# A change to a kernel

A Trainium2 kernel in raw Bass. Each change is traced through the code before it is run; then its result is given, and at the end why.

## The inputs

From the reference program:

~~~python
D_MODEL = 1024
BATCH = 1
SEQ = 256
DEPTH = 2
N_MIXERS = 2
N_META = 16
D_FF = 2816
CONV_WIDTH = 3
HEAD_DIM = 64
V_DIM = 2 * HEAD_DIM
N_HEADS = D_MODEL // (2 * HEAD_DIM)
ROT_DIM = HEAD_DIM // 4
ROPE_THETA = 500000.0
Q_BLOCK = 128
FRONT_PAD = Q_BLOCK - N_META
N_CONV_LAYERS = (DEPTH + N_MIXERS - 1) // N_MIXERS
N_ATTN_LAYERS = DEPTH // N_MIXERS
NORM_EPS = 1e-6
SUBLN_EPS = 1e-5
NEG_INF = -1e30
DEPTH_2 = 1
HEAD_DIM_2 = 128
DSA_HEADS = 4
MOBA_HEADS = 4
IDX_HEADS = 8
IDX_DIM = 64
DSA_TOPK_MAX = 256
MOBA_BLOCK = 256
MOBA_TOPK = 3
D_FF_2 = -(-8 * D_MODEL // 768) * 256
ROPE_THETA_2 = 10000.0
EPS = 1e-6
NEG = -1e30
DSA_Q_BLOCK = 128
MOBA_Q_BLOCK = 32
DSA_W = DSA_HEADS * HEAD_DIM_2
MOBA_W = MOBA_HEADS * HEAD_DIM_2
IN_SIZES = (DSA_W, DSA_W, DSA_W, IDX_HEADS * IDX_DIM, IDX_DIM, IDX_HEADS,
            MOBA_W, MOBA_W, MOBA_W, D_MODEL, D_MODEL)
IN_W = sum(IN_SIZES)
N_MOD = 6
_drawn_inputs = setup_inputs
def setup_inputs(seed=0):
    out = dict(first_inputs(seed))
    for name, value in second_inputs(seed + 1).items():
        if name != "x":
            out[name + "_2"] = value
    return out
def setup_inputs(seed=0):
    import zlib
    import numpy as np
    out = dict(_drawn_inputs(seed))
    spreads = {}
    factors = {'attn_subln_g': 4.648,
     'ln_ffn2': 3.121,
     'b_mod_2': 3.16,
     'g_mix_norm_2': 8.0,
     'g_ffn_norm_2': 6.875,
     'g_q_dsa_2': 8.0,
     'g_k_dsa_2': 8.0,
     'g_q_moba_2': 8.0,
     'g_k_moba_2': 8.0}
    for name, (base, spread) in spreads.items():
        noise = np.random.default_rng([zlib.crc32(name.encode()), seed]).standard_normal(out[name].shape)
        drawn = base * np.exp(spread * noise) if base else spread * noise
        out[name] = __import__('jax').numpy.asarray(drawn.astype(out[name].dtype))
    for name, factor in factors.items():
        out[name] = (out[name] * factor).astype(out[name].dtype)
    return out
~~~

## The kernel

This version passes the check below. Parts that the changes do not touch are left out, as marked.

~~~python
import math
from contextlib import ExitStack
import numpy as np
import concourse.bass as bass
from concourse import mybir
F32, F32R, BF16 = mybir.dt.float32, mybir.dt.float32r, mybir.dt.bfloat16
ACT = mybir.ActivationFunctionType
ALU = mybir.AluOpType
AX = mybir.AxisListType
P = 128
D = 1024
KT = D // P
SEQ, META = 256, 16
TOK = SEQ + META
# ... lines 15 to 18 left out
GROUP = 4
# ... lines 20 to 48 left out
class Stage:
    def __init__(self, plan, name, units, tiles, tokens, k_outer, quad_banks=False, tail=False):
        self.name, self.units, self.tiles, self.T = name, units, tiles, tokens
        self.cols = SEQ + 2 if name == "gate_up" and plan["u"] > N_SHIFTED else tokens
        self.u0, self.t0 = plan["u"], plan["t"]
# ... lines 54 to 66 left out
        for n in range(units):
# ... lines 68 to 80 left out
            if last:
                done += 8 if k_outer else GROUP
# ... lines 83 to 86 left out
    def evicted(self, t):
        return t - self.e_shift
    def tile(self, g):
        if self.name != "w_in":
            return self.t0 + GROUP * g
        return self.t0 + GROUP * (g + 1 if g == 0 else g + 1 - ROW_GROUPS)
    def bank(self, t):
        first = 2 * GROUP if self.name == "w_in" else GROUP
        return (t - self.t0) % 4 if self.quad and t >= self.t0 + first else (t + self.shift) % 8
def build(nc, w_units, mod_units, x_in, vectors, constants, tables2, out):
    ctx = ExitStack()
    with ctx:
# ... lines 99 to 107 left out
        for layer in range(2):
# ... lines 109 to 115 left out
            else:
                stage("qkv", "qkv", 12, 24, TOK, False, True)
# ... lines 118 to 121 left out
        plan["shift"] = GROUP
# ... lines 123 to 131 left out
        for key, n_silu, n_event, n_tiles, x in (
                (("up", 0), 11, 11, FT, 8), ("conv_in", 0, 4, 8, 8), (("up", 1), 11, 11, FT, 8),
                (("up", 2), 11, 11, FT, 8), ("qkv", 0, 4, 8, 8), (("up", 3), 11, 11, FT, 8),
# ... lines 135 to 155 left out
        qk1 = at("qk1", free1 + 4 * TOK * 4, [P, 2, 4, TOK])
# ... lines 157 to 160 left out
        KB = 1024
# ... lines 162 to 168 left out
        gates = at("gates", 32 * KB, [P, 16, SEQ])
# ... lines 170 to 226 left out
        ps = ctx.enter_context(nc.psum_tensor("ps", [P, 8, 512], F32))
# ... lines 228 to 233 left out
        S = {n: sem(n) for n in (
            "hi_ready", "lo_ready", "hi_piece", "lo_piece", "eps_ready", "warm_ready", "warmed", "weights_used", "tile_done", "tile_evicted",
# ... lines 236 to 254 left out
        QK_GROUP, V_GROUP = (0, 2, 3, 5), (1, 4)
        ROW_BANKS = ((0, 1), (2, 3))
        ROW_V, ROW_QK = (0, 3), (1, 2, 4, 5)
        ROW_GAIN, ROW_ROOTS = (2, 3, 0, 1), (0, 1, 3, 4)
        def end_of(st):
            return st.u0 + st.units
# ... lines 261 to 268 left out
        def _(sp):
# ... lines 270 to 274 left out
            first_row = stages["w_in"].u0 + FIRST_ROW
# ... lines 276 to 289 left out
        def _(gp):
# ... lines 291 to 294 left out
            for u in range(MOD_UNITS):
# ... lines 296 to 299 left out
                if u == 3 * MOD_PER:
                    gp.wait_ge(S["x_ready"], X0["qkv"] + 1)
# ... lines 302 to 311 left out
        def _(pe):
            c = Count()
            def three_pass(dst, slot, col, hi, lo, start, stop):
                wh, wl = w_hi[:, slot, col:col + P], w_lo[:, slot, col:col + P]
                pe.matmul(dst, wh, hi, start=start, stop=False)
                pe.matmul(dst, wh, lo, start=False, stop=False)
                return pe.matmul(dst, wl, hi, start=False, stop=stop)
            def hi_passes(dst, slot, col, hi):
                pe.matmul(dst, w_hi[:, slot, col:col + P], hi, start=True, stop=False)
                pe.matmul(dst, w_lo[:, slot, col:col + P], hi, start=False, stop=False)
            def wait_bank(st, t, shift=0):
                n = st.evicted(t - (3 if st.quad else 7))
                if t < st.t0 + 8:
                    if st.after_tail:
                        return
                    if st.first_fresh:
                        n = st.evicted(st.t0)
                elif st.name == "w_in" and t < st.t0 + 3 * GROUP:
                    m = t - st.t0 - 2 * GROUP
                    rows_free(ROW_GROUPS - 2 + m // 2, m % 2)
                    return
                pe.wait_ge(S["tile_evicted"], n + shift)
# ... lines 334 to 342 left out
            def group(st, g, xs, i=0, x_base=None, bank_busy=None, between=None, halves=(0, 1)):
                for half in halves:
                    u = st.u0 + 2 * g + half + (1 if st.name == "w_in" else 0)
                    in_pieces = st.u0 == 0 and g == 0 and half == 0
                    if not in_pieces:
                        pe.wait_ge(S["lo_ready"], u + 1 + 4 * i)
                    for kk in range(4):
                        k = 4 * half + kk
                        hi_first = x_base is not None and k == 0 and st.u0 > 0
                        if hi_first:
                            pe.wait_ge(S["x_hi_ready"], x_base + 1)
                            for m in range(GROUP):
# ... lines 355 to 363 left out
                        if hi_first:
                            for m in range(GROUP):
# ... lines 366 to 368 left out
                        for m in range(0 if not hi_first else GROUP, GROUP):
# ... lines 370 to 374 left out
                            ins = three_pass(ps[:, st.bank(t), 0:st.cols], u % RING, (kk * GROUP + m) * P,
# ... lines 376 to 383 left out
            def paired(st, g, xs, bank_busy=None, between=None, halves=(0, 1)):
                for half in halves:
                    u = st.u0 + 2 * g + half + (1 if st.name == "w_in" else 0)
                    pe.wait_ge(S["lo_ready"], u + 1)
                    for n in range(8):
                        kk, pair = n % 4, n // 4
                        k = 4 * half + kk
                        for m in (2 * pair, 2 * pair + 1):
# ... lines 392 to 396 left out
                            ins = three_pass(ps[:, st.bank(t), 0:st.cols], u % RING, (kk * GROUP + m) * P,
# ... lines 398 to 405 left out
            def slab(st, xs, a_base, n, kk, tiles):
                u, k = st.u0 + n, 2 * n + kk
# ... lines 408 to 412 left out
            def k_outer(st, xs, a_base, done=(), done_units=0, busy=None):
                for n in range(st.units):
                    u = st.u0 + n
# ... lines 416 to 486 left out
            def group_0(st, x_base, part=None):
# ... lines 488 to 493 left out
                if st.u0 == 0:
# ... lines 495 to 502 left out
                group_0(st, x_base, part)
                spread(st.T, bank)
                c.up("rstd_kept")
                group(st, 1, (x_hi, x_lo), bank_busy=lambda m: wait_side(part, m))
            def gate_up(n, x_base, part=None):
                st = stages["up", n]
                first_groups(st, x_base, part)
                with pe.Fori(0, 4) as i:
                    group(st, 2, (x_hi, x_lo), i)
                    group(st, 3, (x_hi, x_lo), i)
                group(st, 10, (x_hi, x_lo))
            pe.wait_ge(S["warm_ready"], 1)
            for n in range(WARM):
                ins = pe.matmul(ps[:, 0, 0:TOK], ident_b[:, :], mask[:, :], start=True, stop=True)
            ins.then_inc(S["warmed"], 1)
            gate_up(0, 0)
            k_outer(stages["down", 0], (a_hi, a_lo), A0["up", 0])
            conv = stages["conv_in"]
            stats(stages["down", 0], conv)
            first_groups(conv, X0["conv_in"], 0)
            with pe.Fori(0, 2) as i:
                group(conv, 2, (x_hi, x_lo), i)
                group(conv, 3, (x_hi, x_lo), i)
            k_outer(stages["conv_out"], (a_hi, a_lo), A0["conv_in"])
            stats(stages["conv_out"], stages["up", 1])
            gate_up(1, X0["up", 1])
            k_outer(stages["down", 1], (a_hi, a_lo), A0["up", 1])
            stats(stages["down", 1], stages["up", 2])
            gate_up(2, X0["up", 2], 1)
            k_outer(stages["down", 2], (a_hi, a_lo), A0["up", 2])
            qkv = stages["qkv"]
            stats(stages["down", 2], qkv)
            def bank7_free():
                for name, n in (("v_stored", c.now("turned")), ("rotation_read", c.now("rotated")),
                                ("head_std", c.now("head_sums")), ("act_in_ready", I0["qkv"] + c.now("head_spread"))):
                    if n:
                        pe.wait_ge(S[name], n)
            def turn(g, w):
                at_token = (0, META, META + P)[w]
                bank7_free()
                pe.wait_ge(S["tile_evicted"], qkv.evicted(qkv.t0 + GROUP * (V_GROUP[g] + 1)))
                for m in range(4):
                    ins = pe.transpose(ps[:, 7, m * P:(m + 1) * P], v1_T[:, m, at_token:at_token + P], ident)
                ins.then_inc(S["turned"], 1)
                c.up("turned")
            def rot(g, m, bank=7):
                if g == 0 and m == 0:
                    pe.wait_ge(rope1_loaded, 32)
                if bank == 7:
# ... lines 552 to 558 stand in the diff
                g, j, qt = s // 4, s // 2 % 2, s % 2
                n = META + P * (qt + 1)
                pe.wait_ge(S["qk_ready"], 4 * g + 2 + 2 * j)
                if s:
                    pe.wait_ge(S["probs_ready"], 2 * s)
                at_q = META + P * qt
                for comp in range(2):
                    rows = slice(64 * comp, 64 * comp + 64)
                    pe.matmul(ps[:, 4 + comp, 0:n], qk1[rows, g % 2, j, at_q:at_q + P],
                              qk1[rows, g % 2, 2 + j, 0:n], start=True, stop=False)
                for comp in range(2):
                    ins = pe.matmul(ps[:, 4 + comp, n - P:n], ident_b[:, :], mask[:, TOK - P:TOK], start=False, stop=True)
                ins.then_inc(S["scored"], 1)
                c.up("scored")
            def turn_p(s):
                pe.wait_ge(S["weights_ready"], c.up("weights_ready"))
                if s:
                    pe.wait_ge(S["head_sq"], s)
                for w, at_key in enumerate((0, META, META + P)[:s % 2 + 2]):
                    ins = pe.transpose(ps[:, 6, w * P:(w + 1) * P], pair_b[:, 0, at_key:at_key + P], ident)
                ins.then_inc(S["p_turned"], 1)
                c.up("p_turned")
            def values(s):
                pe.wait_ge(S["pT_ready"], s + 1)
                n = s % 2 + 2
                pe.wait_ge(S["v_stored"], 3 * (s // 8) + n)
                for w in range(n):
                    ins = pe.matmul(ps[:, 6, 3 * P:4 * P], v1[:, w, s // 2, :], pT1[:, w, :],
                                    start=w == 0, stop=w == n - 1)
                ins.then_inc(S["pv_done"], 1)
                c.up("pv_done")
            def head_sums(squares, bank, columns=range(8), last=7):
                for n in columns:
                    ins = pe.matmul(ps[:, bank, n:n + 1], squares[:, n // 2, (n % 2) * P:(n % 2) * P + P], ones[:, 0:1],
                                    start=True, stop=True)
                if columns[-1] == last:
                    ins.then_inc(S["head_sums"], 1)
                    c.up("head_sums")
            def head_spread(heads, banks):
                pe.wait_ge(S["head_columns"], c.now("head_sums"))
                for h, bank in zip(heads, (b for b in banks for _ in range(2))):
                    for half in range(2):
                        n = 2 * h + half
                        ins = pe.matmul(ps[:, bank, (n % 4) * P:(n % 4) * P + P],
                                        head_col[:, 8 + n:9 + n].broadcast_to([P, P]), ident, start=True, stop=True)
                ins.then_inc(S["head_spread"], 1)
                c.up("head_spread")
            def subln_sums(half, columns=range(8), last=7):
                bank7_free()
# ... lines 608 to 615 left out
            group_0(qkv, X0["qkv"], 2)
            spread(TOK, side_bank(qkv))
            c.up("rstd_kept")
            paired(qkv, 1, xs, bank_busy=lambda m: wait_side(2, m), between={
                1: [lambda: rot(0, 0)], 2: [lambda: rot(0, 2)], 3: [lambda: rot(0, 1)], 4: [lambda: rot(0, 3)],
                7: [lambda: scores(0)]})
            paired(qkv, 2, xs, between={
# ... lines 623 to 628 left out
            paired(qkv, 3, xs, between={
# ... lines 630 to 633 left out
            paired(qkv, 4, xs, between={
# ... lines 635 to 640 left out
            paired(qkv, 5, xs, between={
# ... lines 642 to 653 left out
            def early_slab(k):
                pe.wait_ge(S["tile_evicted"], attn_out.evicted(attn_out.t0))
                slab(attn_out, a_in, A0["qkv"], k // 2, k % 2, early)
            def late_tile(i):
# ... lines 658 to 664 left out
                else:
                    pe.wait_ge(S["act_in_ready"], I0["qkv"] + 4)
                for k in range(6):
                    u = attn_out.u0 + k // 2
# ... lines 669 to 672 left out
            def last_unit():
                u = attn_out.u0 + 3
                pe.wait_ge(S["lo_ready"], u + 1)
                for m in range(8):
                    for k in (6, 7):
                        if m == 0:
                            pe.wait_ge(S["a_ready"], A0["qkv"] + k + 1)
# ... lines 680 to 722 left out
            def small_group():
                u = w_in.u0
# ... lines 725 to 742 left out
            def key_and_weights():
                pe.wait_ge(S["tile_evicted"], w_in.evicted(w_in.t0 + GROUP))
# ... lines 745 to 754 left out
            def rotate_qi(r):
                pe.wait_ge(S["tile_evicted"], w_in.evicted(w_in.t0 + GROUP * 2))
# ... lines 757 to 769 left out
            def turn_tab(n):
                bank7_free()
                pe.wait_ge(S["tab_scaled"], n + 1)
                for comp in range(2):
                    for qt in range(2):
                        at_col = (2 * comp + qt) * P
                        ins = pe.transpose(ps[:, 7, at_col:at_col + P], gates[:, 2 * n + comp, qt * P:(qt + 1) * P], ident)
# ... lines 777 to 785 left out
            def rows(j, between):
                for half in range(2):
                    u = w_in.u0 + FIRST_ROW + 2 * j + half
# ... lines 789 to 792 left out
                    for n, (kk, qt) in enumerate(order):
                        k = 4 * half + kk
                        wh, wl = (w[:, u % RING, 4 * P * kk:4 * P * (kk + 1)] for w in (w_hi, w_lo))
                        if k == 0 and j == 0:
                            pe.wait_ge(S["tile_evicted"], w_in.evicted(w_in.t0 + GROUP))
# ... lines 798 to 803 left out
                        dst = ps[:, ROW_BANKS[j % 2][qt], :]
                        xh, xl = (x[:, k, qt * P:(qt + 1) * P] for x in (x_hi, x_lo))
                        pe.matmul(dst, xh, wh, start=k == 0, stop=False)
                        pe.matmul(dst, xl, wh, start=False, stop=False)
                        ins = pe.matmul(dst, xh, wl, start=False, stop=k == KT - 1)
# ... lines 809 to 815 left out
            def first_gates(between):
                u = w_in.u0 + 15
                pe.wait_ge(S["lo_ready"], u + 1)
                for n in range(8):
                    k, pair = n % 4, n // 4
                    for m in (2 * pair, 2 * pair + 1):
# ... lines 822 to 824 left out
                        ins = three_pass(ps[:, w_in.bank(t), 0:SEQ], u % RING, (k * GROUP + m) * P,
# ... lines 826 to 830 left out
            def scores2(s):
                which, pair, qt = s // 4, s // 2 % 2, s % 2
# ... lines 833 to 840 left out
                for comp in range(2):
                    head = 2 * pair + comp
# ... lines 843 to 858 left out
            def values2(s):
                which, pair, n = s // 4, s // 2 % 2, s % 2 + 1
# ... lines 861 to 864 left out
                for comp in range(2):
                    for kt in range(n):
                        ins = pe.matmul(ps[:, 7, comp * P:comp * P + P], v[:, kt, 2 * pair + comp, :],
# ... lines 868 to 905 left out
        def _(dve):
# ... lines 907 to 916 left out
            def split_to(u_end):
                while nxt[0] < min(u_end, n_units):
                    if quarters[0]:
                        low_piece(4 - quarters[0])
                    else:
                        low_part(nxt[0])
                        nxt[0] += 1
# ... lines 924 to 934 left out
            def low_half():
                low_piece(2 if quarters[0] % 2 == 0 else 1)
            def bcast(row, T, n=2):
                return row[:, 0:T].unsqueeze(1).broadcast_to([P, n, T])
            def gated_eviction(n, g, i=0):
                st = stages["up", n]
                T, t, e = st.T, st.t0 + GROUP * g, E0["up", n] + g
# ... lines 942 to 947 left out
                dve.tensor_tensor(gate, ps[:, b:b + 2, 0:C], bcast(rstd, C), ALU.mult).then_inc(S["tile_evicted"], 2)
                dve.wait_ge(S["tile_done"], t + 4 + 8 * i)
                dve.tensor_tensor(up, ps[:, b + 2:b + 4, 0:C], bcast(rstd, C), ALU.mult).then_inc(S["tile_evicted"], 2)
                dve.wait_ge(S["tile_evicted"], st.evicted(t + 4) + 8 * i)
# ... lines 952 to 964 left out
            def gate_up(n):
                st = stages["up", n]
                for g in range(2):
                    split_to(st.u0 + 2 * g + 5)
                    gated_eviction(n, g)
                split_to(st.u0 + 9)
                with dve.Fori(0, 4) as i:
                    u = st.u0 + 9
# ... lines 973 to 978 left out
                nxt[0] = st.u0 + 25
# ... lines 980 to 1005 left out
            def down(n, mod_work=iter(())):
                st = stages["down", n]
                for n, u in enumerate(range(nxt[0], end_of(st) + 1)):
                    if n in (0, 1, 3, 4, 6, 7):
                        next(mod_work, None)
                    split_to(u + 1)
# ... lines 1012 to 1034 left out
            def tail(st, gain, nx, next_gain, shift=None, normed=True):
                T = st.T
                off = TOK - T
                split_to(nx.u0 + (1 if st is stages["attn_out"] else 2))
# ... lines 1039 to 1055 left out
            def update_and_prepare(T, off, gain, next_gain, shift, normed, nx, update=True, spread=None, src=None, between=None):
# ... lines 1057 to 1061 left out
                for m in range(8 + 2):
# ... lines 1063 to 1072 left out
                    if update and m < 8:
                        if normed:
                            scaled = pair_a[:, m % 2, 0:T]
                            dve.wait_ge(S["vec_chain"], n_v + m + 1)
                        else:
                            scaled = ps[:, src.bank(src.t0 + m), 0:T]
                            dve.wait_ge(S["tile_done"], src.t0 + m + 1)
                        dve.scalar_tensor_tensor(h[:, m, off:off + T], scaled, gain[:, m:m + 1], h[:, m, off:off + T],
# ... lines 1081 to 1113 left out
            def before_evictions(nx, part=None):
                split_to(nx.u0 + 4)
                root(nx.T, between=lambda: split_to(nx.u0 + 5))
# ... lines 1117 to 1122 left out
                split_to(nx.u0 + 5)
# ... lines 1124 to 1153 left out
            split_to(2)
# ... lines 1155 to 1166 left out
            split_to(3)
# ... lines 1168 to 1176 left out
            for g in range(6):
                split_to(conv.u0 + 2 * g + 5)
                t = conv.t0 + GROUP * g
                b = t % 8
                if g < 4:
                    for q, dst in enumerate((pair_a, pair_b)):
                        dve.wait_ge(S["tile_done"], t + 2 + 2 * q)
                        dve.tensor_tensor(dst[:, :, :], ps[:, b + 2 * q:b + 2 * q + 2, 0:TOK], bcast(rstd, TOK),
                                          ALU.mult).then_inc(S["tile_evicted"], 2)
                    dve.wait_ge(S["tile_evicted"], conv.evicted(t + 4))
                    chain(dve.tensor_tensor(pair_a[:, :, :], pair_a[:, :, :], pair_b[:, :, :], ALU.mult))
                    taps = [V_CONV + 8 * j + 2 * g for j in range(3)]
                    for back in range(3):
                        for m in range(2):
                            y, w = f[:, 2 * g + m, back:TOK], vec[:, taps[2 - back] + m:taps[2 - back] + m + 1]
                            if back == 0:
                                ins = dve.tensor_scalar(y, pair_a[:, m, :], w, None, ALU.mult)
                            else:
                                ins = dve.scalar_tensor_tensor(y, pair_a[:, m, 0:TOK - back], w, y, ALU.mult, ALU.add)
                            if m == 0:
                                ins.then_inc(S["vec_chain"], 1)
                                c.up("vec_chain")
                            else:
                                chain(ins)
                else:
                    for q, dst in enumerate((pair_a, pair_b)):
                        k = 4 * (g - 4) + 2 * q
                        e = E0["conv_in"] + 2 * (g - 4) + q
                        dve.wait_ge(S["tile_done"], t + 2 + 2 * q)
                        if g == 5:
                            dve.wait_ge(S["a_ready"], A0["conv_in"] + 2 * q + 2)
                        dve.tensor_tensor(dst[:, :, :], ps[:, b + 2 * q:b + 2 * q + 2, 0:TOK], bcast(rstd, TOK),
                                          ALU.mult).then_inc(S["tile_evicted"], 2)
                        dve.wait_ge(S["tile_evicted"], conv.evicted(t + 2 + 2 * q))
                        dve.tensor_tensor(dst[:, :, :], dst[:, :, :], f[:, k:k + 2, :], ALU.mult)\
                           .then_inc(S["act_in_ready"], 1)
                    for q, src in enumerate((pair_a, pair_b)):
                        k = 4 * (g - 4) + 2 * q
                        dve.wait_ge(S["a_hi_ready"], E0["conv_in"] + 2 * (g - 4) + q + 1)
                        dve.tensor_tensor(a_lo[:, k:k + 2, 0:TOK], src[:, :, :], a_hi[:, k:k + 2, 0:TOK].bitcast(F32),
                                          ALU.subtract).then_inc(S["a_ready"], 2)
            tail(stages["conv_out"], ln(0, 3), stages["up", 1], ln(0, 4))
            before_evictions(stages["up", 1])
            gate_up(1)
            down(1, mod_part(1))
            up2 = stages["up", 2]
            tail(stages["down", 1], g_out[:, 8:16], up2, ln(1, 0))
            before_evictions(up2, part=1)
            gate_up(2)
            down(2, mod_part(2))
# ... lines 1227 to 1235 stand in the diff
                        ins = dve.tensor_tensor(dst[:, m:m + 2, :], ps[:, b:b + 2, 0:T], bcast(rstd, T), ALU.mult)
# ... lines 1237 to 1243 stand in the diff
                col = small[:, s % 4, :]
                dve.wait_ge(S["scored"], s + 1)
                chain(dve.tensor_reduce(col[:, 0:2], ps[:, 4:6, 0:n], AX.X, ALU.max))
                if by is None:
                    ins = dve.tensor_scalar(col[:, 2:4], col[:, 0:2], -scale, None, ALU.mult)
                else:
                    ins = dve.scalar_tensor_tensor(col[:, 2:4], col[:, 0:2], -1.0, by, ALU.mult, ALU.mult)
                ins.then_inc(S["max_ready"], 1)
            def factors():
                s = c.now("weights_ready")
                c.up("weights_ready")
                col = small[:, s % 4, :]
                dve.wait_ge(S["probs_ready"], 2 * s + 2)
                chain(dve.reciprocal(col[:, 6:8], col[:, 4:6]))
                return col
            def peak(s):
                maxima(META + P * (s % 2 + 1), 64 ** -0.5)
            def combine(s):
                n = META + P * (s % 2 + 1)
                col = factors()
                chain(dve.tensor_scalar(pair_a[:, 1, 0:n], pair_a[:, 1, 0:n], col[:, 7:8], lam[:, 5:6], ALU.mult, ALU.mult))
                if s:
                    dve.wait_ge(S["p_turned"], s)
                dve.scalar_tensor_tensor(pair_b[:, 0, 0:n], pair_a[:, 0, 0:n], col[:, 6:7], pair_a[:, 1, 0:n],
                                         ALU.mult, ALU.subtract).then_inc(S["weights_ready"], 1)
                c.up("p_turned")
            def rope(g, m, bank=7):
                x, turned = qk1[:, g % 2, m, :], f[:, 4 + m, :]
                if g == 0 and m == 0:
                    dve.wait_ge(rope1_loaded, 32)
                dve.wait_ge(S["rotated"], c.up("rotated"))
                dve.tensor_tensor(turned, ps[:, bank, 0:TOK], sin1, ALU.mult).then_inc(S["rotation_read"], 1)
                dve.tensor_tensor(x, x, cos1, ALU.mult).then_inc(S["vec_chain"], 1)
                dve.wait_ge(S["rotation_read"], c.up("rotation_read"))
                dve.wait_ge(S["vec_chain"], c.up("vec_chain"))
                dve.tensor_tensor(x, x, turned, ALU.add).then_inc(S["qk_ready"], 1)
            def head_roots(first=0, last=7):
                dve.wait_ge(S["head_std"], c.up("head_std"))
                dve.reciprocal(head_col[:, 8 + first:9 + last], head_col[:, first:last + 1]).then_inc(S["head_columns"], 1)
            def subln(r, bank=7):
                x = o1[:, 2 * r:2 * r + 2, :].rearrange("p a n -> p (a n)")
                dve.wait_ge(S["head_spread"], c.up("head_spread"))
                dve.scalar_tensor_tensor(x, x, g_out[:, 48:49], ps[:, bank, :], ALU.mult, ALU.mult)\
                   .then_inc(S["act_in_ready"], 1)
            def subln_lo(r):
                heads = slice(2 * r, 2 * r + 2)
# ... lines 1290 to 1297 stand in the diff
            low_half()
            rope(0, 2)
            rope(0, 1)
            low_half()
            rope(0, 3)
            low_half()
            evict4(qkv, V_GROUP[0], v1_T[:, :, :], TOK, True)
            peak(0)
            low_half()
            combine(0)
            peak(1)
            low_half()
            combine(1)
# ... lines 1311 to 1320 stand in the diff
            rope(1, 2)
            rope(1, 1)
            rope(1, 3)
# ... lines 1324 to 1332 stand in the diff
            rope(2, 0)
            combine(6)
            low_half()
            peak(7)
            rope(2, 2)
            combine(7)
            rope(2, 1)
            low_half()
            rope(2, 3)
            low_half()
            dve.wait_ge(S["turned"], 3)
            evict4(qkv, V_GROUP[1], v1_T[:, :, :], TOK, True)
            peak(8)
            head_roots()
            low_half()
            combine(8)
            peak(9)
            low_half()
            combine(9)
# ... lines 1352 to 1363 stand in the diff
            peak(12)
            head_roots(0, 3)
            rope(3, 1)
            combine(12)
            low_half()
            peak(13)
            rope(3, 3)
            combine(13)
            peak(14)
            subln(2)
            combine(14)
            subln_lo(2)
            peak(15)
            low_half()
            combine(15)
            low_half()
            head_roots(4, 7)
            subln(3)
            subln_lo(3)
            tail(stages["attn_out"], ln(1, 3), stages["up", 3], ln(1, 4))
            before_evictions(stages["up", 3])
            gate_up(3)
            down(3, mod_part(3))
            w_in = stages["w_in"]
            second_gains(0)
            tail(stages["down", 3], g_out[:, 24:32], w_in, gain2[:, 0:8], shift=mod[:, 0:8])
            def rotation(dst, which, x, r=None):
                cos, sin = tab[:, 2 * which, :], tab[:, 2 * which + 1, :]
                dve.wait_ge(S["rotated"], c.up("rotated"))
                if r is None:
                    swapped = ps[:, 3, 0:SEQ]
                else:
                    x, dst = x[:, 2 * r:2 * r + 2, :], dst[:, 2 * r:2 * r + 2, :]
                    cos, sin = bcast(cos, SEQ), bcast(sin, SEQ)
                    swapped = ps[:, 7, :].rearrange("p (a n) -> p a n", a=2)
                ins = dve.tensor_tensor(dst, swapped, sin, ALU.mult)
                if r is None:
                    for qt in range(2):
                        ins = dve.tensor_scalar(wi[:, qt, :], ps[:, 3, SEQ + qt * P:SEQ + qt * P + 8], IDX_SCALE,
                                                None, ALU.mult)
                ins.then_inc(S["rotation_read"], 1)
                dve.tensor_tensor(x, x, cos, ALU.mult).then_inc(S["vec_chain"], 1)
                dve.wait_ge(S["rotation_read"], c.up("rotation_read"))
                dve.wait_ge(S["vec_chain"], c.up("vec_chain"))
                dve.tensor_tensor(x, x, dst, ALU.add).then_inc(S["roped"], 1)
                c.up("roped")
            def idx_add(r):
                qt, heads = ((0, range(8)), (1, range(4)), (1, range(4, 8)))[r]
# ... lines 1412 to 1427 left out
                    chain(dve.match_replace(x, top8[:, :], x, TAKEN))
            def select(qt):
                n = P * (qt + 1)
                x = score[:, qt, 0:n]
                chain(dve.tensor_scalar(x, x, TAKEN / 2, NEG, ALU.is_gt, ALU.mult))
                dve.tensor_tensor(sel[:, qt, 0:n], x, mask[:, META + P - P * qt:META + P - P * qt + n],
                                  ALU.add).then_inc(S["sel_ready"], 1)
            def scale_tables():
                for n in range(4):
                    dve.tensor_scalar(gates[:, 2 * n:2 * n + 2, :], tab[:, 0:2, :], vec[:, V_GQK + ROW_GAIN[n]:V_GQK + ROW_GAIN[n] + 1],
                                      None, ALU.mult).then_inc(S["tab_scaled"], 1)
            def row_roots(n, qt=None):
                first, end = (0, 8) if qt is None else (4 * qt, 4 * qt + 4)
                dve.wait_ge(S["head_std"], c.up("head_std"))
                dst = q_col[:, n // 2, :] if n % 2 == 0 else head_col[:, 8 + first:8 + end]
                dve.reciprocal(dst, head_col[:, first:end]).then_inc(S["head_columns"], 1)
            def row_rope(n, qt):
                if n % 2 == 0:
                    j = ROW_QK[n]
                    src = ps[:, ROW_BANKS[j % 2][qt], :].rearrange("p (a n) -> p a n", a=HEADS2)
                    dve.wait_ge(S["row_sums"], 2 * n + qt + 1)
                else:
                    src = row_k[:, qt, :, :]
                    dve.wait_ge(S["row_scaled"], n - 1 + qt + 1)
                dve.wait_ge(S["tab_stored"], 4)
                if n or qt:
                    dve.wait_ge(S["row_roped"], 2 * n + qt)
                straight, crossed, dst = row_parts[:, 0, :, :], row_parts[:, 1, :, :], row_out[:, qt, :, :]
                cos, sin = (bcast(row_tab[:, n, comp, qt, :], P, HEADS2) for comp in range(2))
                dve.tensor_tensor(straight, src, cos, ALU.mult).then_inc(S["vec_chain"], 1)
                dve.tensor_tensor(crossed, src, sin, ALU.mult).then_inc(S["row_products"], 1)
                dve.wait_ge(S["vec_chain"], c.up("vec_chain"))
                dve.wait_ge(S["row_products"], c.up("row_products"))
                if n:
                    dve.wait_ge(S["rows_turned"], 2 * n - 2 + qt + 1)
                half = P // 2
                dve.tensor_tensor(dst[:, :, 0:half], straight[:, :, 0:half], crossed[:, :, half:P], ALU.subtract)
                dve.tensor_tensor(dst[:, :, half:P], straight[:, :, half:P], crossed[:, :, 0:half], ALU.add)\
                   .then_inc(S["row_roped"], 1)
            def peak2(s):
                first = 4 * (s % 2) + 2 * (s // 2 % 2)
                maxima(P * (s % 2 + 1), None, q_col[:, s // 4, first:first + 2])
            def normalise(s):
                n = P * (s % 2 + 1)
                col = factors()
                dve.wait_ge(S["p_turned"], c.now("p_turned"))
                for comp in range(2):
                    ins = dve.tensor_scalar(pair_b[:, comp, 0:n], pair_a[:, comp, 0:n], col[:, 6 + comp:7 + comp],
# ... lines 1476 to 1483 stand in the diff
            dve.wait_ge(S["tile_done"], w_in.t0 + 4)
            dve.tensor_copy(ki[:, :], ps[:, 0, 0:SEQ])
            dve.tensor_copy(wi_T[:, :], ps[:, 1, 0:SEQ]).then_inc(S["tile_evicted"], 4)
            dve.wait_ge(S["tile_evicted"], w_in.evicted(w_in.t0 + 4))
            split_to(u0 + 5)
            dve.wait_ge(tables_loaded, 16)
            rotation(work1[:, 0, :], 1, ki[:, :])
            scale_tables()
            split_to(u0 + 6)
            store(0, qi)
            rotation(work1, 1, qi, 0)
            low_half()
            rotation(work1, 1, qi, 1)
            low_half()
            idx_add(0)
            low_half()
            low_half()
            idx_add(1)
            low_half()
            low_half()
            idx_add(2)
            take_best(0, TOPK // 8 - 3)
            row_rope(0, 0)
            low_half()
            row_rope(0, 1)
            low_half()
            row_roots(0)
            low_half()
            take_best(0, 3)
            low_half()
            row_roots(1, 0)
            row_rope(1, 0)
            row_roots(1, 1)
            low_half()
            row_rope(1, 1)
            low_half()
            take_best(1, 2)
            low_half()
            low_half()
            peak2(0)
            low_half()
            normalise(0)
            peak2(1)
            low_half()
            normalise(1)
            take_best(1, 1)
            peak2(2)
            low_half()
            normalise(2)
            peak2(3)
            low_half()
            normalise(3)
            row_rope(2, 0)
            low_half()
            row_rope(2, 1)
            low_half()
            row_roots(2)
            low_half()
            take_best(1, 2)
            low_half()
            row_roots(3, 0)
            row_rope(3, 0)
            row_roots(3, 1)
            low_half()
            row_rope(3, 1)
            low_half()
            take_best(1, TOPK // 8 - 5)
            for qt in range(2):
                select(qt)
            low_half()
            store(7, gates[:, 0:4, :])
            low_half()
            low_half()
            peak2(4)
            normalise(4)
            peak2(5)
            low_half()
            normalise(5)
# ... lines 1562 to 1578 stand in the diff
            dve.wait_ge(S["gate_ready"], 4)
            for m in range(0, 8, 2):
                t = dsa.t0 + m
                dve.wait_ge(S["tile_done"], t + 2)
                dve.tensor_tensor(gates[:, m:m + 2, :], ps[:, dsa.bank(t):dsa.bank(t) + 2, 0:SEQ], gates[:, m:m + 2, :],
                                  ALU.mult).then_inc(S["tile_evicted"], 2)
            split_to(end_of(moba) + 2)
            for n in range(4 + 2):
                if n < 4:
                    m = 2 * n
                    t = moba.t0 + m
                    dve.wait_ge(S["tile_done"], t + 2)
                    dve.tensor_tensor(gates[:, 8 + m:10 + m, :], ps[:, moba.bank(t):moba.bank(t) + 2, 0:SEQ], gates[:, 8 + m:10 + m, :],
                                      ALU.mult).then_inc(S["tile_evicted"], 2)
                if 1 <= n < 5:
                    m = 2 * (n - 1)
                    dve.wait_ge(S["tile_evicted"], moba.evicted(moba.t0 + m + 2))
                    dve.tensor_tensor(gates[:, m:m + 2, :], gates[:, m:m + 2, :], gates[:, 8 + m:10 + m, :],
                                      ALU.add).then_inc(S["act_in_ready"], 1)
                if n >= 2:
                    m = 2 * (n - 2)
                    dve.wait_ge(S["a_hi_ready"], E0["br"] + n - 2 + 1)
                    dve.tensor_tensor(z_lo[:, m:m + 2, :], gates[:, m:m + 2, :], z_hi[:, m:m + 2, :].bitcast(F32),
                                      ALU.subtract).then_inc(S["a_ready"], 2)
            second_gains(1)
            shift_columns(mod[:, 24:32])
            tail(w_out, mod[:, 16:24], stages["up", 4], gain2[:, 8:16], normed=False)
            before_evictions(stages["up", 4])
            gate_up(4)
            down(4)
            last = stages["down", 4]
            for m in range(8):
                dve.wait_ge(S["tile_done"], last.t0 + m + 1)
                dve.scalar_tensor_tensor(h[:, m, META:TOK], ps[:, last.bank(last.t0 + m), 0:SEQ], mod[:, 40 + m:41 + m],
                                         h[:, m, META:TOK], ALU.mult, ALU.add).then_inc(S["h_ready"], 1)
        @block.scalar
        def _(act):
            c = Count()
            nxt = [0]
            def high_part(u, i=0):
                act.wait_ge(raw_loaded[u % RING], 16 * (u // RING + 1) + 16 * i)
                if u >= RING:
                    name, n = used_by[u - RING]
                    act.wait_ge(S[name], n + (8 if name == "tile_done" else 2) * i)
                act.activation(w_hi[:, u % RING, :], raw[:, u % RING, :], ACT.Copy).then_inc(S["hi_ready"], 1)
            quarters = [0]
            def high_piece():
                u, first = nxt[0], quarters[0]
# ... lines 1627 to 1635 left out
            def split_to(u_end):
                while nxt[0] < min(u_end, n_units):
                    high_part(nxt[0])
                    nxt[0] += 1
            def gated(n, g, i=0):
                st = stages["up", n]
                T, t = st.T, st.t0 + GROUP * g
                act.wait_ge(S["tile_evicted"], st.evicted(t + 2) + 8 * i)
# ... lines 1644 to 1652 left out
            def gate_up(n):
                st = stages["up", n]
                for g in range(2):
                    split_to(st.u0 + 2 * g + 5)
                    gated(n, g)
                split_to(st.u0 + 9)
                with act.Fori(0, 4) as i:
                    u = st.u0 + 9
# ... lines 1661 to 1666 left out
                nxt[0] = st.u0 + 25
# ... lines 1668 to 1678 left out
            def tail(st, nx, next_gain, full=False, normed=True):
                T = st.T
                off = TOK - T
                split_to(nx.u0 + (1 if st is stages["attn_out"] else 2))
# ... lines 1683 to 1694 left out
            def prepare(T, off, next_gain, full, bank, hi=x_hi, update=True, split_after=None):
                for m in range(8):
# ... lines 1697 to 1702 left out
                    if m == split_after:
                        split_to(1)
# ... lines 1705 to 1710 left out
            def before_evictions(nx, bank):
                split_to(nx.u0 + 5)
# ... lines 1713 to 1739 left out
            split_to(2)
# ... lines 1741 to 1746 left out
            split_to(3)
# ... lines 1748 to 1755 left out
            for g in range(6):
                split_to(conv.u0 + 2 * g + 5)
# ... lines 1758 to 1762 left out
            up1, up2, qkv, up3, w_in = (stages["up", 1], stages["up", 2], stages["qkv"], stages["up", 3], stages["w_in"])
# ... lines 1764 to 1769 left out
            tail(stages["down", 2], qkv, ln(1, 2))
            before_evictions(qkv, side_bank(qkv))
# ... lines 1772 to 1807 left out
            def subln_hi(r):
                heads = slice(2 * r, 2 * r + 2)
                act.wait_ge(S["act_in_ready"], I0["qkv"] + r + 1)
                act.activation(a_hi_s[:, heads, :], o1[:, heads, :], ACT.Copy).then_inc(S["a_hi_ready"], 1)
            def split():
                split_to(nxt[0] + 1)
# ... lines 1814 to 1912 left out
            def store_rows(n, qt):
                dst = qkv2[("q_b", "k_b", "q_a", "k_a")[n]]
                act.wait_ge(S["rows_turned"], 2 * n + qt + 1)
                act.activation(dst[:, :, qt * P:(qt + 1) * P], ps[:, 7, :].rearrange("p (a n) -> p a n", a=HEADS2),
# ... lines 1917 to 1921 left out
            def relu(r):
# ... lines 1923 to 1925 left out
                dst = (work1, work2)[r % 2][:, :, :].rearrange("p (b a) n -> p b (a n)", b=2)
                act.activation(dst, ps[:, 4:6, :], ACT.Relu).then_inc(S["idx_relu"], 1)
# ... lines 1928 to 1951 left out
            split_to(w_in.u0 + 6)
# ... lines 1953 to 2035 left out
            for k in range(4):
                act.wait_ge(S["tile_evicted"], w_in.evicted(w_in.t0 + GROUP * (k + 3)))
                act.activation(gates[:, 4 * k:4 * k + 4, :], gates[:, 4 * k:4 * k + 4, :], ACT.Sigmoid)\
                   .then_inc(S["gate_ready"], 1)
            dsa, moba = stages["br_dsa"], stages["br_moba"]
            split_to(end_of(dsa) + 3)
            split_to(end_of(moba) + 3)
            for m in range(0, 8, 2):
                act.wait_ge(S["act_in_ready"], I0["br"] + m // 2 + 1)
                act.activation(z_hi[:, m:m + 2, :], gates[:, m:m + 2, :], ACT.Copy).then_inc(S["a_hi_ready"], 1)
# ... lines 2046 to 2052 left out
            split_to(n_units)
# ... lines 2054 to 2086 left out
def _layout(a):
# ... lines 2088 to 2090 left out
    def pairs(w, starts):
# ... lines 2092 to 2094 left out
    def gate_up(w):
        return grouped(pairs(w, [s for g in range(FT // 2) for s in (256 * g, FF + 256 * g)]))
    units = []
    for i in range(2):
        units += [gate_up(a["ffn1_w_gu"][i]), k_outer(a["ffn1_w_down"][i])]
        if i == 0:
            w = a["conv_w_in"][0]
            units += [grouped(np.concatenate([pairs(w, [s for g in range(4) for s in (D + 256 * g, 2 * D + 256 * g)]),
                                              w[:, 0:D]], axis=1)),
                      k_outer(a["conv_w_out"][0])]
        else:
            w = a["attn_w_qkv"][0]
            v = 2 * D
            units += [grouped(pairs(w, [0, D, v, v + 256, 256, D + 256, 512, D + 512, v + 512, v + 768, 768, D + 768])),
# ... lines 2109 to 2146 left out
~~~

## The check

Each version is built for the chip and then run in the instruction-level simulator with its race detector on. The run must end, and the outputs must be finite and agree with the reference within bounds. A version can fail by a data race, a semaphore race, a deadlock, NaN or inf, wrong values, a read of memory that it has not written, or a refusal by the build. The simulator fills memory that was never written with NaN and refuses most reads of bytes that still belong to an earlier tile.

## Change 1, to the kernel above

~~~diff
--- before.py
+++ after.py
@@ -552,7 +552,7 @@
                     bank7_free()
                 else:
                     pe.wait_ge(S["probs_ready"], 2 * c.now("scored"))
-                pe.wait_ge(S["tile_evicted"], qkv.evicted(qkv.t0 + GROUP * (QK_GROUP[g] + 1)))
+                pe.wait_ge(S["tile_evicted"], qkv.evicted(qkv.t0 + GROUP * QK_GROUP[g] + (2 if g > 0 and m < 2 else 4)))
                 pe.matmul(ps[:, bank, 0:TOK], rot1, qk1[:, g % 2, m, :], start=True, stop=True).then_inc(S["rotated"], 1)
                 c.up("rotated")
             def scores(s):
@@ -1227,9 +1227,9 @@
             qkv = stages["qkv"]
             tail(stages["down", 2], g_out[:, 16:24], qkv, ln(1, 2))
             before_evictions(qkv, part=2)
-            def evict4(st, g, dst, T, scaled):
+            def evict4(st, g, dst, T, scaled, pairs=(0, 1)):
                 t = st.tile(g)
-                for m in (0, 2):
+                for m in (2 * pair for pair in pairs):
                     b = st.bank(t + m)
                     dve.wait_ge(S["tile_done"], t + m + 2)
                     if scaled:
@@ -1237,7 +1237,7 @@
                     else:
                         ins = dve.tensor_copy(dst[:, m:m + 2, :], ps[:, b:b + 2, 0:T])
                     ins.then_inc(S["tile_evicted"], 2)
-                dve.wait_ge(S["tile_evicted"], st.evicted(t + 4))
+                dve.wait_ge(S["tile_evicted"], st.evicted(t + 2 * pairs[-1] + 2))
             def maxima(n, scale, by=None):
                 s = c.now("scored")
                 c.up("scored")
@@ -1290,8 +1290,8 @@
                 dve.wait_ge(S["a_hi_ready"], E0["qkv"] + r + 1)
                 dve.tensor_tensor(a_lo_s[:, heads, :], o1[:, heads, :], a_hi_s[:, heads, :].bitcast(F32),
                                   ALU.subtract).then_inc(S["a_ready"], 2)
-            def evict_qk(g):
-                evict4(qkv, QK_GROUP[g], qk1[:, g % 2, :, :], TOK, True)
+            def evict_qk(g, pairs=(0, 1)):
+                evict4(qkv, QK_GROUP[g], qk1[:, g % 2, :, :], TOK, True, pairs)
             evict_qk(0)
             low_half()
             rope(0, 0)
@@ -1311,10 +1311,11 @@
             peak(2)
             combine(2)
             peak(3)
-            low_half()
+            evict_qk(1, (0,))
             combine(3)
             low_half()
-            evict_qk(1)
+            evict_qk(1, (1,))
+            low_half()
             low_half()
             rope(1, 0)
             low_half()
@@ -1324,9 +1325,10 @@
             peak(4)
             low_half()
             combine(4)
+            evict_qk(2, (0,))
             peak(5)
             low_half()
-            evict_qk(2)
+            evict_qk(2, (1,))
             combine(5)
             low_half()
             peak(6)
@@ -1352,12 +1354,13 @@
             peak(10)
             combine(10)
             subln(0)
+            evict_qk(3, (0,))
             peak(11)
             low_half()
             subln(1)
             combine(11)
             subln_lo(0)
-            evict_qk(3)
+            evict_qk(3, (1,))
             rope(3, 0)
             rope(3, 2, bank=4)
             subln_lo(1)
@@ -1476,8 +1479,8 @@
                                             None, ALU.mult)
                 ins.then_inc(S["weights_ready"], 1)
                 c.up("p_turned")
-            def store(g, dst):
-                evict4(w_in, g, dst[:, :, :], SEQ, False)
+            def store(g, dst, pairs=(0, 1)):
+                evict4(w_in, g, dst[:, :, :], SEQ, False, pairs)
             u0 = w_in.u0
             split_to(u0 + 4)
             mod_evict(3, 2)
@@ -1562,17 +1565,21 @@
             peak2(6)
             low_half()
             normalise(6)
+            store(8, gates[:, 4:8, :], (0,))
             peak2(7)
-            store(8, gates[:, 4:8, :])
+            store(8, gates[:, 4:8, :], (1,))
             normalise(7)
+            split_to(u0 + 23)
+            store(9, gates[:, 8:12, :], (0,))
             split_to(u0 + 24)
-            store(9, gates[:, 8:12, :])
-            split_to(u0 + 26)
+            store(9, gates[:, 8:12, :], (1,))
+            split_to(u0 + 25)
             for which in range(2):
                 heads = slice(4 * which, 4 * which + 4)
                 dve.wait_ge(S["a_hi_ready"], E0["w_in"] + which + 1)
                 dve.tensor_tensor(o2_lo[:, heads, :], f[:, heads, 0:SEQ], o2_hi[:, heads, :].bitcast(F32),
                                   ALU.subtract).then_inc(S["a_ready"], 4)
+            split_to(u0 + 26)
             store(10, gates[:, 12:16, :])
             dsa, moba, w_out = stages["br_dsa"], stages["br_moba"], stages["w_out"]
             split_to(end_of(dsa) + 3)
~~~

### Trace

1. The diff in order.
- PE `rot`: for `g > 0` and `m < 2` the `tile_evicted` threshold falls from four tiles to two. It reads `qk1[:, g % 2, m]`.
- `evict4` and `evict_qk` gain `pairs`; the closing wait becomes `t + 2 * pairs[-1] + 2`.
- Group 1 of qk: pair 0 is evicted between `peak(3)` and `combine(3)`, pair 1 after `combine(3)`; one `low_half()` moves later.
- Group 2: pair 0 moves before `peak(5)`.
- Group 3: pair 0 moves before `peak(11)`, ahead of `subln(1)` and `combine(11)`.
- `store` gains `pairs`; `store(8)` is split around `peak2(7)`, `store(9)` around `split_to(u0 + 24)`. `split_to(u0 + 26)` moves behind the `o2_lo` subtraction, with `u0 + 25` before it.

2. `evict4` by hand. With `(0,)`, m = 0: wait `tile_done >= t + 2`, copy banks b and b+1, increment by 2, wait `evicted(t + 2)`. With `(1,)`, m = 2: wait `t + 4`, banks b+2 and b+3, increment by 2, wait `evicted(t + 4)`. With `(0, 1)`, `pairs[-1]` is 1 and the wait is the old one. Both calls of each group are present, so the total is unchanged. Groups go in order 0, V 1, 2, 3, V 4, 5, matching `QK_GROUP = (0, 2, 3, 5)` and `V_GROUP = (1, 4)`. No increment is duplicated or lost.

3. Can `rot(1, 0)` read tiles not yet evicted? Threshold `evicted(t0 + 8 + 2)` is met only by the pair 0 copy of group 2, which writes `qk1[:, 1, 0:2]`. `m` of 0 or 1 lies in that pair. `rot(1, 2)` keeps +4. DVE may then be writing `qk1[:, 1, 2:4]`, different bytes. For g = 0 the old +4 stays. In `rot` on bank 7, `bank7_free()` still precedes the matmul, so the earlier start does not overwrite a live bank 7. The read is ordered.

4. Does DVE `rope` read before its data? `rope(1, 0)` follows `evict_qk(1, (1,))`, which waits for `evicted(t + 4)`. `rope(2, 0)` and `rope(3, 0)` follow their second pairs in the same way. Closed on the DVE side. The Trainium skill's VectorE page says a same-engine read after write needs a semaphore; these waits supply it.

5. Does `evict_qk(2, (0,))` overwrite live data? It writes `qk1[:, 0, 0:2]`. Its readers are `rot(0, *)`, the group 0 ropes, and `scores(0)` to `scores(3)`, where `g = s // 4 = 0`. DVE has passed `peak(4)`, with `scored >= 5`, and matmuls complete in program order by the TensorE page of the Trainium skill. The last reader is done.

6. `evict_qk(3, (0,))` writes `qk1[:, 1, 0:2]`. Readers are `rot(1, *)`, the group 1 ropes, and `scores(4)` to `scores(7)`; `peak(10)` needed `scored >= 11`. Covered. `evict_qk(1, (0,))` is the first use of slot 1 for these tiles and touches no `pair_a`, so `combine(3)` still finds its probabilities.

7. PSUM: while DVE reads pair 0's two banks, may PE write the same banks? PE moves on to pair 1 in b+2 and b+3. The next group's tile t waits in `wait_bank` for `evicted(t - 3)`, meaning tile t-4 has been evicted. Banks stay disjoint.

8. Weights for group 2, which needs units u0+4 and u0+5. `before_evictions` leaves `nxt = u0 + 5`. Half-unit calls up to `combine(1)`: 1 after `evict_qk(0)`, then 2 through 6. That completes u0+5, u0+6 and u0+7. So `evict_qk(1, (0,))` waits on a group whose low parts exist. At `rope(1, 0)` the count was 9 before; now it is 7, 8, 9 after `combine(3)` and the two further calls. Same total. Group 3 needs up to u0+7: present. Group 5 needs u0+11, which is the 14th half: 10 at `rope(1, 2)`, 13 at `peak(6)`, 14 after `combine(6)`. Present before `evict_qk(3, (0,))`.

9. Is there a cycle through the attention work? DVE now waits for group 2's pair 0 before `combine(3)`, and PE's `turn_p(3)` waits for `combine(3)`. `paired` finishes pair 0 at n = 3 of the second half. A cycle forms only if `turn_p(3)` stands before that slot. The `between` entries of group 2 are left out. The same question holds for group 3: `scores(6)` needs probabilities of step 5, hence `peak(5)`. It also holds for group 5: `turn_p(11)` needs `combine(11)`. Printed DVE order shows that steps 0 to 3 all follow group 1's eviction, so the fourth step likely falls late in group 2. Steps 8 to 11 likewise follow group 4's eviction. No printed line forms a cycle; a residual risk stays open.

10. In group 5, `subln(1)` now stands behind pair 0. PE's `bank7_free()` waits for `I0["qkv"] + c.now("head_spread")`. With one spread issued, `subln(0)` satisfies it, and that stands before the moved eviction. Only a bank 7 use after the second spread and before pair 0 would hang. Those entries are also left out.

11. `w_in` part: `tile(8)` is in the group using units u0+17 and u0+18, since `u = u0 + 2g + half + 1`. After `split_to(u0 + 6)` there are 29 half calls up to `normalise(6)`: `nxt` is u0+20 with one half more. Low parts are ready. `peak2(7)` now comes behind pair 0; its consumers are the probabilities of step 7 and then `normalise(7)`, which already stood behind the whole of `store(8)`. The `p_turned` path therefore gains no new dependency before group 8 ends.

12. `store(9, (0,))` needs units u0+19 and u0+20. `split_to(u0 + 23)` completes u0+20, u0+21 and u0+22 first. `split_to(u0 + 24)` then adds unit u0+23 before pair 1. Group 10 uses u0+21 and u0+22, ready before `store(10)`. `split_to(u0 + 25)` needs less than the old `u0 + 26`, so the `o2_lo` work cannot be held longer; `u0 + 26` still precedes `store(10)` as before.

13. `gates[:, 4:6]` earlier: older contents are the scaled tables of n = 2, read by `turn_tab`. `row_rope` for all n has passed after `wait_ge(S["tab_stored"], 4)`, so the transposes are finished. ACT's sigmoid for k = 1 waits for `evicted` of the full group, so a half-filled slice is not touched. Operands keep their shape `[P, 2, T]` and dtype, legal for VectorE reading PSUM.

14. Weighing: counts, semaphore totals, overwrites and banks all close. The riskiest new access is the early write of `qk1[:, 0, 0:2]`, closed by `peak(4)`'s wait `scored >= 5`. The one candidate failure is a hang through the unseen `between` placement, for which the printed code gives no evidence. The forecast is a pass.

Verdict before the run: it passes the check (chance of passing: 82 in 100).

### Result

The version passed the check. It also gave the right result on a Trainium2 chip.

## Why change 1 passed

A near version failed with a data race:

~~~text
PsumBankConflict: PSUM bank conflict (core 0): PE WRITE(ps) and the earlier DVE READ(ps) both use PSUM bank 7, partitions 0-31, and nothing orders them: the earlier instruction is DVE instruction #673 and engine PE is only synchronized with DVE instructions through #672.
Prior Instruction I-11294 : DVE TensorTensor out=[dt.float32@qk1_56_set+544:[[2176, 128], [1, 544]]] in=[dt.float32@ps_set+3072:[[4096, 128], [512, 2], [1, 272]], dt.float32@rstd_87_set:[[272, 128], [0, 2], [1, 272]]] op=AluOpType.mult  update:S[tile_evicted]+=2
[cut]
~~~

From that version to this one:

~~~diff
--- before.py
+++ after.py
@@ -553,5 +553,5 @@
                 else:
                     pe.wait_ge(S["probs_ready"], 2 * c.now("scored"))
-                pe.wait_ge(S["tile_evicted"], qkv.evicted(qkv.t0 + GROUP * QK_GROUP[g] + (2 if m < 2 else 4)))
+                pe.wait_ge(S["tile_evicted"], qkv.evicted(qkv.t0 + GROUP * QK_GROUP[g] + (2 if g > 0 and m < 2 else 4)))
                 pe.matmul(ps[:, bank, 0:TOK], rot1, qk1[:, g % 2, m, :], start=True, stop=True).then_inc(S["rotated"], 1)
                 c.up("rotated")
~~~

The easiest place to break was `rot`, which now starts after two evicted tiles while DVE may still be reading the group's other pair in PSUM. Its default output is bank 7, and `bank7_free()` waits for V stores, rotation reads and head work, never for `tile_evicted`. The bank map decides it. `bank(t)` gives `(t - self.t0) % 4` from `t0 + GROUP` on, for the `qkv` stage, built with `quad_banks` True. So groups 2, 3 and 5 sit in banks 0 to 3, with pair 1 in banks 2 and 3, and a rotation into bank 7 or 4 shares nothing with them. Group 0 is outside that branch and uses banks 4 to 7. Only the +4 threshold keeps its `rot(0, 0)` off bank 7, and `g > 0` preserves it.

The near version used +2 for group 0 as well. Its message shows DVE reading `ps_set+3072`, two banks of 512, which is banks 6 and 7, into `qk1_56_set+544`, tile 2 of slot 0. PE, synchronized only through #672, writes bank 7; the PE instruction is not printed and is likely `rot(0, 0)`. The rule that a PE write must be ordered with a DVE access to the same bank and quadrant is in the message and in the Trainium skill's PSUM page. The other split pairs keep their order, increments and closing waits.

The trace in hindsight. The forecast was right. Steps 2, 5, 6 and 8 carried it: eviction totals, the `scored` values 5 and 11, and the half-unit counts (6 by `combine(1)`, 9 at `rope(1, 0)`, 14 after `combine(6)`) all recount correctly, as do the 29 half calls of step 11. Step 3 is false where it says "`bank7_free()` still precedes the matmul, so the earlier start does not overwrite a live bank 7": that function waits for no eviction. Bank 7 is safe because groups past 0 use banks 0 to 3, and because group 0 keeps +4. Step 3 noted that +4 without its reason. Steps 9 and 10 rested on left-out `between` entries; the completed run settles that no deadlock forms there.

To carry over. When an eviction wait is shortened from a whole group to one pair, check the waiting instruction's output bank as well as its inputs, against the banks of the pair still being read, and work out the first group separately if its bank formula differs.
